# A change to a kernel

A Trainium2 kernel in raw Bass. Each change is traced through the code before it is run; then its result is given, and at the end why.

## The inputs

From the reference program:

~~~python
D_MODEL = 1024
BATCH = 1
SEQ = 256
DEPTH = 2
N_EVEN = (DEPTH + 1) // 2
N_ODD = DEPTH // 2
D_A = D_MODEL // 2
D_B = D_MODEL // 2
CONV_A = 31
CONV_B = 3
D_IN_EVEN = 2 * D_A + 3 * D_B
D_RNN = D_MODEL
RNN_BLOCK = 256
RNN_HEADS = D_RNN // RNN_BLOCK
CONV_C = 4
LRU_C = 8.0
N_EXPERTS = 16
N_EXPERT_GROUPS = 4
EXPERTS_PER_GROUP = N_EXPERTS // N_EXPERT_GROUPS
TOP_K = 2
D_EXPERT = D_MODEL
MOE_BLOCK = 128
LN_EPS = 1e-5
ALPHA = (2.0 * DEPTH) ** 0.25
BETA = (8.0 * DEPTH) ** -0.25
HEAD_DIM = 64
A_HEADS = 4
IDX_HEADS = 8
IDX_DIM = 64
DSA_TOPK_MAX = 256
DSA_IDX_SCALE = (IDX_HEADS ** -0.5) * (IDX_DIM ** -0.5)
B_HEADS = 4
MOBA_BLOCK = 256
MOBA_TOPK = 3
MOBA_Q_CHUNK = 64
C_HEADS = 8
Q_BLOCK = 128
D_FF = 2816
ROPE_THETA = 10000.0
RMS_EPS = 1e-6
A_WIDTH = A_HEADS * HEAD_DIM
B_WIDTH = B_HEADS * HEAD_DIM
C_WIDTH = C_HEADS * HEAD_DIM
MIX_WIDTH = A_WIDTH + B_WIDTH + C_WIDTH
IN_WIDTH = sum(IN_SIZES)
_drawn_inputs = setup_inputs
def setup_inputs(seed=0):
    out = dict(first_inputs(seed))
    for name, value in second_inputs(seed + 1).items():
        if name != "x":
            out[name + "_2"] = value
    return out
def setup_inputs(seed=0):
    import zlib
    import numpy as np
    out = dict(_drawn_inputs(seed))
    spreads = {}
    factors = {'even_a_ln_g': 2.682,
     'even_a_ln_b': 2.754,
     'odd_b_gate_a': 7.209,
     'odd_b_gate_x': 6.414,
     'a_q_norm_2': 6.952,
     'a_k_norm_2': 7.623,
     'b_q_norm_2': 7.714,
     'b_k_norm_2': 7.604,
     'c_q_norm_2': 6.119,
     'c_k_norm_2': 6.311}
    for name, (base, spread) in spreads.items():
        noise = np.random.default_rng([zlib.crc32(name.encode()), seed]).standard_normal(out[name].shape)
        drawn = base * np.exp(spread * noise) if base else spread * noise
        out[name] = __import__('jax').numpy.asarray(drawn.astype(out[name].dtype))
    for name, factor in factors.items():
        out[name] = (out[name] * factor).astype(out[name].dtype)
    return out
~~~

## The kernel

This version passes the check below. Parts that the changes do not touch are left out, as marked.

~~~python
from contextlib import ExitStack
import concourse.bass as bass
from concourse import mybir
ALU = mybir.AluOpType
ACT = mybir.ActivationFunctionType
AX = mybir.AxisListType.X
F32 = mybir.dt.float32
F32R = mybir.dt.float32r
I32 = mybir.dt.int32
P = 128
SEQ = 256
TB = SEQ // P
D = 1024
KC = D // P
SLOT = 2048
RAW_SLOTS = 6
SPLIT_SLOTS = 3
AHEAD = 3
DEPTH = 2
ALPHA = (2.0 * DEPTH) ** 0.25
# ... lines 21 to 23 left out
CONV_A = 31
CONV_B = 3
# ... lines 26 to 34 left out
NE = 16
NG = 4
EPG = NE // NG
CAP = 64
ROUNDS = SEQ // CAP
MOE_ROWS = 4
# ... lines 41 to 46 stand in the diff
MOE_RAW_AT = MOE_OWN_AT + MOE_OWN
MOE_XT_AT = MOE_RAW_AT + RAW_SLOTS // 2
MOE_SLOTS = MOE_XT_AT + 1
D_FF = 2816
FF_COLS = 256
FF_GROUPS = D_FF // FF_COLS
FF_CHUNKS = 3 * FF_GROUPS
X_LAYERS = 5
HD = 64
IN_WIDTH = 3792
IN_COLS = 474
# ... lines 58 to 74 left out
OUT_CHUNKS = KC // 2
# ... lines 76 to 78 left out
C_ODD_OUT = C_ODD_IN + 2 * (2 * D // 512)
C_LAYERS = C_ODD_OUT + OUT_CHUNKS
C_FFN1 = 0
C_MIX_IN = C_FFN1 + FF_CHUNKS
C_MIX_OUT = C_MIX_IN + 2 * IN_GROUPS
C_FFN2 = C_MIX_OUT + KC
# ... lines 85 to 99 left out
class N:
    def __init__(self, base, *terms):
        self.base = base + sum(r * k for r, k in terms if isinstance(r, int))
        self.terms = tuple((r, k) for r, k in terms if not isinstance(r, int))
    def __add__(self, n):
        return N(self.base + n, *self.terms)
    def __sub__(self, n):
        return self + (-n)
    def times(self, m):
        return N(self.base * m, *[(r, k * m) for r, k in self.terms])
    def plus(self, reg, k):
        if isinstance(reg, int):
            return self + reg * k
        return N(self.base, *self.terms, (reg, k))
    @property
    def v(self):
        out = self.base
        for r, k in self.terms:
            out = r * k + out
        return out
# ... lines 120 to 125 left out
def build_program(nc, A, out):
    ctx = ExitStack()
    with ctx:
        base = (nc.sbuf_base + 63) // 64 * 64
        place = [base]
# ... lines 131 to 138 left out
        def sem(name):
            return ctx.enter_context(nc.semaphore(name))
        raw_base = place[0]
        raw = [at(f"raw{i}", [P, SLOT]) for i in range(RAW_SLOTS)]
        split_base = place[0]
        w_hi = [at(f"w_hi{i}", [P, SLOT], F32R) for i in range(SPLIT_SLOTS)]
        w_lo = [at(f"w_lo{i}", [P, SLOT], F32R) for i in range(SPLIT_SLOTS)]
        x = at("x", [P, TB, D])
        xt_base = place[0]
        xT_both = at("xT_both", [P, KC, 2, SEQ], F32R)
        xT_hi, xT_lo = xT_both[:, :, 0], xT_both[:, :, 1]
        ident = at("ident", [P, P])
# ... lines 151 to 167 left out
        onec = at("onec", [P, 1])
        stats = at("stats", [P, TB, 2, 6])
        mv = at("mv", [P, TB, 2])
        std = at("std", [P, TB])
        squares = at("squares", [P, 4])
        rstd = at("rstd", [P, TB])
# ... lines 174 to 179 left out
        count_i = at("count_i", [P, 1], I32)
        region = place[0]
        xp = nc.alloc_sbuf_tensor_at("xp", [P, TB, D], F32, offset=region)
        lng = at("lng", [P, D])
        lnb = at("lnb", [P, D])
        region1 = place[0]
        place[0] = region1
# ... lines 187 to 198 left out
        place[0] = region1
        u_rec = at("u_rec", [P, 2, TB, 512])
        place[0] = region1
# ... lines 202 to 206 left out
        place[0] = at_conv
        lru_r = at("lru_r", [P, KC, SEQ])
        place[0] = after_conv
# ... lines 210 to 213 left out
        place[0] = (nc.sbuf_usable_end - 2 * SLOT * 4) // 32 * 32
        gate_w = [at(f"gate_w{i}", [P, SLOT]) for i in range(2)]
        place[0] = region
        yT = nc.alloc_sbuf_tensor_at("yT", [P, KC, SEQ], F32, offset=region)
        u_gate = at("u_gate", [P, 2, TB, 512])
        place[0] = region1
# ... lines 220 to 225 left out
        heT = at("heT", [P, KC, CAP])
        gated = Y = hid
        raw_xT = nc.alloc_sbuf_tensor_at("raw_xT", [P, KC, SEQ], F32, offset=xt_base)
# ... lines 229 to 234 stand in the diff
        gscore = at("gscore", [P, TB, NG])
        grank = at("grank", [P, TB, NG])
# ... lines 237 to 248 left out
        place[0] = region
# ... lines 250 to 260 left out
        place[0] = region
# ... lines 262 to 264 left out
        QK = at("QK", [P, TB, 2560])
# ... lines 266 to 275 left out
        place[0] = after_qkt
# ... lines 277 to 279 left out
        place[0] = after_qkt
        place[0] = after_mix
# ... lines 282 to 295 left out
        acc = ctx.enter_context(nc.psum_tensor("acc", [P, 4, 512], F32))
        W = ctx.enter_context(nc.psum_tensor("W", [P, 4, 512], F32))
        landed = [sem(f"landed{i}") for i in range(RAW_SLOTS)]
        hi_ready = sem("hi_ready")
        lo_ready = sem("lo_ready")
        used = sem("used")
# ... lines 302 to 304 left out
        ident_ok = sem("ident_ok")
        vec_ps = sem("vec_ps")
        vecs_ok = sem("vecs_ok")
        wr_ok = sem("wr_ok")
        xt_ps, xt_hi_s, xt_lo_s = sem("xt_ps"), sem("xt_hi_s"), sem("xt_lo_s")
        tm_act = sem("tm_act")
        vec_in = sem("vec_in")
        ln_in = sem("ln_in")
        ln_mv, ln_std, ln_rs = sem("ln_mv"), sem("ln_std"), sem("ln_rs")
        ln_acc0, ln_raw, ln_turned, ln_copied = sem("ln_acc0"), sem("ln_raw"), sem("ln_turned"), sem("ln_copied")
        ln_x0 = sem("ln_x0")
        x_ready = sem("x_ready")
        ev = {n: sem("ev_" + n) for n in ("pad", "a", "bx", "tp", "tr", "product", "summed", "conv", "back", "mv", "std", "an", "an_ps", "silu", "done")}
        od = {n: sem("od_" + n) for n in ("pad", "tp", "tr", "xc", "gates_in", "gates", "ri", "nla", "exp", "m2", "sqrt", "done", "sp", "sp2")}
# ... lines 319 to 324 stand in the diff
        mx = {n: sem("mx_" + n) for n in ("in", "sq", "ss", "std", "copied", "blank", "qkp", "qkd", "dup", "qkt", "qkta", "is", "relu",
                                          "bias", "wide", "decay", "decay_sb", "z", "ln", "s", "sb", "p", "t", "te", "o", "at", "cg", "ib")}
        ov = [{n: sem(f"ov{i}_" + n) for n in ("landed", "free", "tensor", "scalar", "vector")} for i in range(DEPTH)]
        stored = sem("stored")
        block = ctx.enter_context(nc.Block())
        def slot_of(c):
            return c.base % RAW_SLOTS
        def split_slot(c):
            return c.base % SPLIT_SLOTS
        def landed_count(c):
            return N(16 * (c.base // RAW_SLOTS + 1), *[(r, 16 * (k // RAW_SLOTS)) for r, k in c.terms])
        def moe_count(layer, m):
            slot = m % MOE_SLOTS
            a_layer = len(range(slot, MOE_LAYER, MOE_SLOTS))
            return 16 * (layer * a_layer + m // MOE_SLOTS + 1)
        def raw_freed(layer, i):
            return ring_freed(layer, MOE_RAW_AT + i // 2)
        def ring_freed(layer, slot):
            return MOE_LAYER * layer + MOE_LAYER - 1 - (MOE_LAYER - 1 - slot) % MOE_SLOTS + 1
# ... lines 344 to 346 left out
        def ov_done(o, step, k):
            engine = next(n for n, steps in OV_STEPS.items() if step in steps)
# ... lines 349 to 356 stand in the diff
            l, i = divmod(call.base - 4, 4)
            return 8 + 20 * l + (0, 4, 12, 16)[i]
        def root_count(call):
            l, i = divmod(call.base, 3)
# ... lines 361 to 378 left out
        def rotate(eng, src_at, dst_at, heads, scratch, between=None):
            w = heads * HD
            src = proj[:, :, src_at:src_at + w].rearrange("p b (h d) -> p b h d", d=HD)
            dst = QK[:, :, dst_at:dst_at + w].rearrange("p b (h d) -> p b h d", d=HD)
# ... lines 383 to 394 left out
        def _(sp):
            def load(c, src, shape, after_moe=None):
# ... lines 397 to 401 left out
                dst = raw[slot_of(c)][:, 0:k * n].rearrange("p (k n) -> p k n", k=k)
# ... lines 403 to 405 left out
            def projection(c0, w, groups, n, first=0, after_moe=None, order=range(KC), whole=0):
                for j in range(first, groups):
                    for half in range(2):
                        i = 2 * j + half
                        if RAW_SLOTS <= i < RAW_SLOTS + whole:
                            sp.wait_ge(used, (c0 + (i - RAW_SLOTS + 1)).v)
# ... lines 412 to 416 left out
            def out_pairs(c0, w, order):
                for i in range(OUT_CHUNKS):
                    load(c0 + i, rows(w, order[2 * i] * P, 2, 0, D), (2, D))
            def fetch(layer, m):
                e, i, q = m // MOE_CHUNKS, m % MOE_CHUNKS // MOE_Q, m % MOE_Q
# ... lines 422 to 428 stand in the diff
                first, second, third = sorted(range(MOE_RAW_AT, MOE_XT_AT), key=last_split)
                sp.wait_ge(lo_ready, last_split(first))
                fetch(layer, first)
                if layer == 0:
                    sp.wait_ge(lo_ready, last_split(second))
                    fetch(layer, second)
                sp.wait_ge(*last_own_free)
                fetch(layer, MOE_RAW_AT - 1)
                if layer:
                    sp.wait_ge(lo_ready, last_split(second))
# ... lines 439 to 441 left out
                sp.wait_ge(*region_free)
# ... lines 443 to 465 left out
            def ffn(c0, l, which):
# ... lines 467 to 469 left out
                def up(w, c, j):
                    src = w[:, bass.ds(j * FF_COLS, FF_COLS)].rearrange("(k p) n -> p k n", p=P)
# ... lines 472 to 475 left out
                def down(c, j):
                    src = wd[bass.ds(j * FF_COLS, FF_COLS), :].rearrange("(k p) n -> p k n", p=P)
# ... lines 478 to 533 left out
        def _(pool):
# ... lines 535 to 543 left out
            for i, names in enumerate(VEC_SETS):
                r = 0
                for name, n in names:
# ... lines 547 to 549 left out
                    src = flat.rearrange("(r c) -> r c", c=P)
# ... lines 551 to 574 left out
            def layer_norm(layer):
                pool.wait_ge(me["ga"], NE * (layer + 1))
                load_ln(2 * layer)
                pool.wait_ge(x_ready, 2 * layer + 2)
                load_ln(2 * layer + 1)
            pool.wait_ge(tm_act, 4)
            g.tensor_tensor(u_even[:, :, 1536:2048], u_even[:, :, 1536:2048], u_even[:, :, 2048:2560],
# ... lines 582 to 591 stand in the diff
                    src = A[name][bass.ds(l, 1)].rearrange("a d -> (a d)").partition_broadcast(P)
                    pool.dma_start(head_gain[:, i, :], src).then_inc(mx["in"], 16)
                for i, name in enumerate(("c_q_norm_2", "c_k_norm_2")):
                    for r in range(2):
                        pool.dma_start(c_gain[r * HD:(r + 1) * HD, i:i + 1], A[name][bass.ds(l, 1)].rearrange("a d -> d a")).then_inc(mx["in"], 16)
                src = A["forget_bias_2"][bass.ds(l, 1)].rearrange("a d -> (a d)").partition_broadcast(P)
                pool.dma_start(fb[:], src).then_inc(mx["in"], 16)
# ... lines 599 to 610 left out
        def _(act):
            s = nc.scalar
            def split(c, cols=SLOT, after_moe=None):
                if after_moe is not None:
                    act.wait_ge(moe_used, MOE_LAYER * (after_moe + 1))
                act.wait_ge(landed[slot_of(c)], landed_count(c).v)
                if c.terms or c.base >= SPLIT_SLOTS:
                    act.wait_ge(used, (c - (SPLIT_SLOTS - 1)).v)
                s.activation(w_hi[split_slot(c)][:, 0:cols], raw[slot_of(c)][:, 0:cols], ACT.Copy).then_inc(hi_ready, 1)
# ... lines 620 to 631 left out
            def layer_norm_router(layer):
# ... lines 633 to 637 left out
                                     W[:, 2 * b + h, :].rearrange("p (k t) -> p k t", k=4), ACT.Copy).then_inc(ln_copied, 1)
                act.drain()
                act.wait_ge(ln_mv, 3 * layer + 1)
# ... lines 641 to 646 stand in the diff
            def upper(q, src):
                s.activation(xT_hi[:, 2 * q:2 * q + 2, :], src.rearrange("p (a t) -> p a t", a=2), ACT.Copy).then_inc(xt_hi_s, 1)
# ... lines 649 to 654 left out
            act.sem_inc(hi_ready, 1)
# ... lines 656 to 667 left out
            def channels(i):
                act.wait_ge(ev["tp"], i + 1)
                for kk in range(2):
                    c = 2 * i + kk
                    dst = (aT[:, c % 4, CONV_A - 1:], bxT[:, c % 4, CONV_B - 1:], bbT[:, c % 4, :])[c // 4]
# ... lines 673 to 765 left out
            def more_rounds(layer):
                o = ov[layer]
                with act.Fori(0, ROUNDS - 1) as r:
                    with act.Fori(0, NE) as e:
                        k = N(0, (r, NE), (e, 1))
                        act.wait_ge(*ov_done(o, "gathered", k))
                        s.activation(xe[0][:, :, 0:CAP], W[:, 3, :].rearrange("p (k t) -> p k t", t=CAP), ACT.Copy).then_inc(o["scalar"], 1)
# ... lines 773 to 777 left out
                        s.activation(gated[:], W[:, 0, :], ACT.Silu).then_inc(o["scalar"], 1)
                        act.wait_ge(o["free"], (k.times(24) + (3 * KC + 1)).v)
                        s.activation(Y[:], W[:, 2, :], ACT.Copy, scale=gslot[:]).then_inc(o["scalar"], 1)
            def whole_copies(b):
                for h in range(2):
                    act.wait_ge(xt_ps, turned_already(N(2)) + 2 * b + h + 1)
# ... lines 784 to 789 stand in the diff
            whole_copies(0)
            split(N(C_ODD_IN + 2))
# ... lines 792 to 794 left out
            for q in range(4):
                s.activation(xT_hi[:, 2 * q:2 * q + 2, :], whole_xT[:, 2 * q:2 * q + 2, :], ACT.Copy).then_inc(xt_hi_s, 1)
            act.wait_ge(od["pad"], 1)
            def columns(j):
                act.wait_ge(used, C_ODD_IN + 2 * j + 2)
                for b in range(TB):
                    dst = (u_rec, u_gate)[j // 2][:, j % 2, b, :]
# ... lines 802 to 848 left out
            gelu(2)
            gelu(3)
# ... lines 851 to 867 stand in the diff
                act.wait_ge(rm["row"], (at0 + 1).v)
                s.activation(root_row[:], acc[:, 0, 0:SEQ], ACT.Copy).then_inc(rm["row_in"], 1)
            def mean_squares(call):
                act.wait_ge(x_ready, (call + X_LAYERS).v)
# ... lines 872 to 874 left out
                s.activation(std[:], squares[:, 0:TB], ACT.Sqrt, bias=rmeps[:]).then_inc(rm["std"], 1)
# ... lines 876 to 878 left out
            def ffn(c0, g0, last):
                def silu(f, n):
# ... lines 881 to 887 stand in the diff
                    for t in range(2):
                        c = (c0 + (2 + 3 * t)).plus(i, 6)
# ... lines 890 to 902 left out
            def mixer(l, c0):
# ... lines 904 to 912 left out
                def evict(j, last=False):
# ... lines 914 to 916 left out
                    for b in range(TB):
                        done = s.activation(proj[:, b, IN_COLS * j:IN_COLS * (j + 1)], W[:, (2 * j + b) % 4, 0:IN_COLS],
# ... lines 919 to 1008 left out
                for k in range(2, KC - 1):
                    split(c0 + (C_MIX_OUT + k + AHEAD), D if k + AHEAD < KC else SLOT)
            for l in range(DEPTH):
                c0 = N(C_LAYERS).plus(l, LAYER_CHUNKS)
                if l == 0:
                    block_root(1, 1)
# ... lines 1015 to 1020 stand in the diff
                    turned(N(5, (l, 4)), gain_of("mix_norm_2", l), b)
                split(c0 + (C_FFN1 + FF_CHUNKS - 1 + AHEAD))
                mean_squares(N(1, (l, 3)))
                mixer(l, c0)
# ... lines 1025 to 1030 stand in the diff
                    root_table()
                    for k in range(AHEAD - 1):
                        split(c0 + (LAYER_CHUNKS + k))
        @block.vector
        def _(dve):
            v = nc.vector
            def rest(c, cols=SLOT):
                dve.wait_ge(hi_ready, (c + 1).v)
                v.tensor_tensor(w_lo[split_slot(c)][:, 0:cols], raw[slot_of(c)][:, 0:cols],
                                w_hi[split_slot(c)][:, 0:cols].bitcast(F32), ALU.subtract).then_inc(lo_ready, 1)
# ... lines 1041 to 1055 left out
            def layer_norm_router(layer, count):
# ... lines 1057 to 1067 left out
                v.drain().then_inc(ln_mv, 1)
                dve.wait_ge(ln_std, 3 * layer + 1)
                v.reciprocal(rstd[:], std[:])
                v.drain()
                v.scalar_tensor_tensor(nmr[:], mv[:, :, 0], -1.0, rstd[:], ALU.mult, ALU.mult)
                v.drain().then_inc(ln_rs, 1)
                wide = [P, TB, NE]
                v.tensor_tensor(router_fix[:], router_sums[:, 0, layer].unsqueeze(1).to_broadcast(wide), nmr[:].unsqueeze(2).to_broadcast(wide), ALU.mult)
# ... lines 1076 to 1101 stand in the diff
            v.memset(onec[:], 1.0)
            v.memset(aT[:, :, 0:CONV_A - 1], 0.0)
            v.memset(bxT[:, :, 0:CONV_B - 1], 0.0)
            v.drain().then_inc(ev["pad"], 1)
            dve.wait_ge(x_in, 16)
            dve.sem_inc(x_ready, 1)
            def lower(q, src, count):
                dve.wait_ge(xt_hi_s, count)
                v.tensor_tensor(xT_lo[:, 2 * q:2 * q + 2, :], src.rearrange("p (a t) -> p a t", a=2), xT_hi[:, 2 * q:2 * q + 2, :].bitcast(F32),
                                ALU.subtract).then_inc(xt_lo_s, 1)
            lower(2, W[:, 2, :], 1)
            lower(3, W[:, 3, :], 2)
            dve.sem_inc(lo_ready, 1)
# ... lines 1115 to 1118 left out
            def convolve(first, last_tap):
                for k in range(first, last_tap):
                    for c in range(4 if k >= CONV_A_PE else 2):
                        tap = vec("even_a_dw", 4 * k + c)
                        src = aT[:, c, k:k + SEQ]
# ... lines 1124 to 1154 left out
            for k in range(CONV_B):
                for c in range(4):
                    tap = vec("even_b_dw", 4 * k + c)
                    src = bxT[:, c, k:k + SEQ]
# ... lines 1159 to 1168 left out
            v.tensor_tensor(xT_lo[:, 4:8, :], cb[:], xT_hi[:, 4:8, :].bitcast(F32), ALU.subtract).then_inc(ev["done"], 1)
# ... lines 1170 to 1191 left out
            v.tensor_tensor(xT_lo[:, 0:4, :], a2[:], xT_hi[:, 0:4, :].bitcast(F32), ALU.subtract).then_inc(ev["done"], 1)
# ... lines 1193 to 1226 left out
            def experts(layer):
                i = layer
                dve.wait_ge(rt["logits"], i + 1)
                wide = [P, TB, NE]
# ... lines 1231 to 1256 left out
                v.scalar_tensor_tensor(pos[:, :, 0:NE], W[:, 1, 0:TB * NE].rearrange("p (b e) -> p b e", b=TB), 1.0, top2[:],
                                       ALU.add, ALU.mult)
                v.tensor_reduce(count_max[:], W[:, 1, TB * NE:(TB + 1) * NE], AX, ALU.max)
                v.drain()
                v.tensor_scalar(pos[:, :, 0:NE], pos[:, :, 0:NE], -1.0, None, ALU.add)
# ... lines 1262 to 1267 stand in the diff
                    v.drain()
                    for b in range(TB):
                        v.scalar_tensor_tensor(x[:, b, :], x[:, b, :], rstd[:, b:b + 1], lnb[:], ALU.mult, ALU.add)
                    v.drain().then_inc(x_ready, 1)
                def pick_tokens(e):
                    for b in range(TB):
                        last = v.tensor_scalar(pick[e % 4][:, b, :], slot_ids[:, 0, :], pos[:, b, e:e + 1], None, ALU.is_equal)
                    last.then_inc(me["pick"], 1)
# ... lines 1276 to 1295 left out
            def more_rounds(layer):
                o = ov[layer]
                dve.wait_ge(me["sc"], NE * (layer + 1))
                with dve.Fori(0, ROUNDS - 1) as r:
                    with dve.Fori(0, NE) as e:
# ... lines 1301 to 1309 left out
                        dve.wait_ge(*ov_done(o, "hidden_turned", k))
                        v.tensor_copy(heT[:].rearrange("p (h k) t -> p k h t", h=2),
# ... lines 1312 to 1319 stand in the diff
            rest(N(C_ODD_IN + 2))
            for q in range(4):
                dve.wait_ge(xt_hi_s, turned_already(N(2)) + q + 1)
                own = slice(2 * q, 2 * q + 2)
                v.tensor_tensor(xT_lo[:, own, :], whole_xT[:, own, :], xT_hi[:, own, :].bitcast(F32), ALU.subtract).then_inc(xt_lo_s, 1)
            def convolve(h):
                for k in range(CONV_C):
                    for c in range(4 * h, 4 * h + 4):
                        tap = vec("odd_c_dw", 8 * k + c)
                        src = xrT[:, c, k:k + SEQ]
# ... lines 1330 to 1341 left out
                v.tensor_tensor(xT_lo[:, own], xc[:, own], xT_hi[:, own].bitcast(F32), ALU.subtract).then_inc(od["done"], 1)
# ... lines 1343 to 1378 left out
            halves_of(4, 2)
            halves_of(6, 2)
# ... lines 1381 to 1389 stand in the diff
                v.scalar_tensor_tensor(x[:, 0, :], sums[:, 0:2, :].rearrange("p a n -> p (a n)"), scale, x[:, 0, :], ALU.mult, ALU.add)
                v.drain().then_inc(rm["x0"], 1)
            def add_second(count, sums=acc):
                scale = half_root[:, 1:2] if sums is acc else 1.0
                dve.wait_ge(used, count.v)
                v.scalar_tensor_tensor(x[:, 1, 0:512], sums[:, 2, :], scale, x[:, 1, 0:512], ALU.mult, ALU.add)
                v.drain().then_inc(rm["x1a"], 1)
                v.scalar_tensor_tensor(x[:, 1, 512:], sums[:, 3, :], scale, x[:, 1, 512:], ALU.mult, ALU.add)
                v.drain().then_inc(x_ready, 1)
            def reciprocal_root(count, blocks):
                dve.wait_ge(rm["std"], count)
                v.reciprocal(rstd[:, blocks], std[:, blocks])
                v.drain().then_inc(rm["rs"], 1)
            def inverse_roots(call):
                dve.wait_ge(rm["std"], root_count(call) + 1)
# ... lines 1405 to 1408 left out
                last.then_inc(rm["xd"], 1)
                v.tensor_scalar(half_root[:], rstd[:], 0.5, None, ALU.mult)
            def turned_x(call, gain):
                scaled(N(4 + 4 * (call.base // 3) + (0, 1, 3)[call.base % 3]), gain)
            def gain_of(name, l):
# ... lines 1414 to 1423 stand in the diff
                def up_sums(f, sm, n):
                    dve.wait_ge(sm, n.v)
                    v.tensor_reduce(up_sum[:, f, :], W[:, 2 * f + 1, :].rearrange("p (h t) -> p t h", h=2), AX, ALU.add)
                    v.drain().then_inc(ff["h"], 1)
                def hidden(parity, f, n):
                    dve.wait_ge(ff["sg"], (n + (f + 1)).v)
                    v.tensor_tensor(hb[:, f, :], up_sum[:, f, :], sg[:, f, :], ALU.mult)
                    v.drain()
                    hi, lo = hT_hi[:, parity, f, :], hT_lo[:, parity, f, :]
                    v.tensor_copy(hi, hb[:, f, :])
                    v.drain()
# ... lines 1435 to 1445 stand in the diff
                group(0, g0, c0, c0 + 3, g0.base // (2 * FF_GROUPS) + 1)
                rest(c0 + 4)
# ... lines 1448 to 1459 left out
            def mixer(l, c0):
# ... lines 1461 to 1469 left out
                def normalise(r, between=None):
# ... lines 1471 to 1475 left out
                    for b in range(TB):
                        heads = proj[:, b, at0:at0 + n * HD]
                        dst = heads if r < 2 else QK[:, b, 1536:2560]
# ... lines 1479 to 1515 left out
                def finish(u):
# ... lines 1517 to 1520 left out
                    for r in range(2):
                        dst = attn[:, b, 256 * grp:256 * (grp + 1)].rearrange("p (a r d) -> p r a d", r=2, d=HD)[:, r]
# ... lines 1523 to 1603 left out
                for u in range(8):
# ... lines 1605 to 1615 left out
                    if u == 7:
                        rest(c0 + (C_MIX_OUT + AHEAD), D)
                    finish(u)
                attention_rests((3,))
                for k in range(1, KC - 2):
                    rest(c0 + (C_MIX_OUT + k + AHEAD), D if k + AHEAD < KC else SLOT)
# ... lines 1622 to 1630 stand in the diff
                ffn(c0 + C_FFN1, N(0, (l, 4 * FF_GROUPS)), False)
                add_first(N(1, (l, 3)))
                turned(N(5, (l, 4)), gain_of("mix_norm_2", l), 0)
# ... lines 1634 to 1652 left out
        def _(pe):
# ... lines 1654 to 1667 left out
            def wait_block(call, b, kc):
                if kc % 2 == 0:
                    pe.wait_ge(xt_lo_s, turned_already(call) + 4 * b + kc // 2 + 1)
            def idle_products(n, bank):
                for _ in range(n):
                    t.matmul(bank.rearrange("p (a k) -> p a k", a=4), zeros[:], zeros[:].unsqueeze(1).to_broadcast([P, 4, P]),
                             start=True, stop=True)
# ... lines 1675 to 1678 left out
            def half_group(c0, j, half, n, turned=None):
# ... lines 1680 to 1683 left out
                hi, lo = w_hi[split_slot(c)], w_lo[split_slot(c)]
# ... lines 1685 to 1691 left out
            def into_acc(c, kn, a_hi, a_lo, first, final, ends=None, midway=None, sums=acc):
                pe.wait_ge(lo_ready, (c + 1).v)
                hi, lo = w_hi[split_slot(c)], w_lo[split_slot(c)]
                steps = [(k, b) for b in range(TB) for k in range(kn)] if final else [(k, b) for k in range(kn) for b in range(TB)]
                for k, b in steps:
                    tok = slice(b * P, (b + 1) * P)
                    st, sp_ = first and k == 0, final and k == kn - 1
                    for n in range(2):
                        cols = slice(k * D + 512 * n, k * D + 512 * (n + 1))
                        t.matmul(sums[:, 2 * b + n, :], a_hi(k)[:, tok], hi[:, cols], start=st, stop=False)
                        t.matmul(sums[:, 2 * b + n, :], a_hi(k)[:, tok], lo[:, cols], start=False, stop=False)
                    for n in range(2):
                        cols = slice(k * D + 512 * n, k * D + 512 * (n + 1))
# ... lines 1705 to 1840 left out
            def experts(layer):
# ... lines 1842 to 1863 left out
                idle_products(6, W[:, 0, :])
                pe.wait_ge(me["pick"], NE * layer + 2)
                pe.wait_ge(me["xp"], layer + 1)
# ... lines 1867 to 1880 stand in the diff
                    tokens = xe[e // 2 % 2][:, :, CAP * (e % 2):CAP * (e % 2 + 1)]
                    for q in range(MOE_Q):
                        pe.wait_ge(me["xe"], NE * layer + 2 * (e // 2) + q + 1)
# ... lines 1884 to 1889 stand in the diff
                        pair = e // 2 + 1
                        pe.wait_ge(me["pick"], NE * layer + 2 * pair + 2)
                        pe.wait_ge(me["xe"], NE * layer + e + 2)
                        gather_pair(pair, e % 2, 3)
# ... lines 1894 to 1904 stand in the diff
                pe.sem_inc(o["free"], 1)
                with pe.Fori(0, ROUNDS - 1) as r:
                    with pe.Fori(0, NE) as e:
                        k = N(0, (r, NE), (e, 1))
                        def row(i, bank, stationary, kc):
# ... lines 1910 to 1952 left out
            def gate_products(h):
                pe.wait_ge(od["xc"], h // 2 + 1)
                for jc in range(2):
# ... lines 1956 to 1958 left out
                    for part in range(2):
                        for ic in range(2):
                            cols = slice((2 * h + ic) * 256 + jc * P, (2 * h + ic) * 256 + (jc + 1) * P)
# ... lines 1962 to 1990 left out
            for i, ready in enumerate((1, 1, 2, 3)):
# ... lines 1992 to 1995 left out
                pe.wait_ge(od["done"], ready)
                into_acc(N(C_ODD_OUT + i), 2, lambda k: xT_hi[:, 2 * i + k, :], lambda k: xT_lo[:, 2 * i + k, :], i == 0, i == OUT_CHUNKS - 1,
# ... lines 1998 to 2003 stand in the diff
                        if first:
                            wait_block(call, 0, kc)
                        cols = slice(kc * FF_COLS + f * P, kc * FF_COLS + (f + 1) * P)
                        wide, narrow = W[:, bank, :], W[:, bank, 0:SEQ]
                        if kc < KC - 1:
                            t.matmul(wide, hi[:, cols], xT_both[:, kc].rearrange("p h t -> p (h t)"), start=(kc == 0), stop=False)
                            t.matmul(narrow, lo[:, cols], xT_hi[:, kc, :], start=False, stop=False)
                        else:
                            t.matmul(narrow, lo[:, cols], xT_hi[:, kc, :], start=False, stop=False)
# ... lines 2013 to 2019 stand in the diff
                            pe.wait_ge(ff["h"], (n + (f + 1 - 2)).v)
                        if f == 0:
                            pe.wait_ge(lo_ready, (c + (i + 1)).v)
                        columns(c + i, f, 2 * f + i, first and f == 0 and i == 0).then_inc(used if f else ff["first"], 1)
                def down(c, parity, n, first, final, midway=None):
                    pe.wait_ge(ff["hT"], n.v)
                    into_acc(c, 2, lambda k: hT_hi[:, parity, k, :], lambda k: hT_lo[:, parity, k, :], first, final, rm["acc0"] if final else None, midway)
                def root_products():
                    pe.wait_ge(rm["xd"], norm_count)
                    for b in range(TB):
                        last = t.matmul(acc[:, 0, b * P:(b + 1) * P], tri[:, P:2 * P], inv_root[:, b, :], start=True, stop=True)
                    last.then_inc(rm["row"], 1)
                after = {4: 0, 7: 2, 8: 3, 11: 5}[call.base]
                if after_mixer(call):
# ... lines 2034 to 2041 stand in the diff
                def group(c, j_par, n, first):
                    up(c, n)
                    down(c + 2, j_par, n, first, False)
# ... lines 2045 to 2050 left out
            def mixer(l, c0):
# ... lines 2052 to 2054 left out
                def first_half(half, b):
                    pe.wait_ge(lo_ready, (c + half + 1).v)
                    hi, lo = w_hi[split_slot(c + half)], w_lo[split_slot(c + half)]
# ... lines 2058 to 2215 left out
def kernel(**inputs):
# ... lines 2217 to 2222 left out
    for name, a in {**inputs, "rope_cos": cos, "rope_sin": sin}.items():
        a = np.ascontiguousarray(a)
        arrays[f"in_{name}"] = a
        A[name] = nc.dram_tensor(f"in_{name}", a.shape, mybir.dt.from_np(a.dtype), kind="ExternalInput").ap()
# ... lines 2227 to 2230 left out
~~~

## The check

Each version is built for the chip and then run in the instruction-level simulator with its race detector on. The run must end, and the outputs must be finite and agree with the reference within bounds. A version can fail by a data race, a semaphore race, a deadlock, NaN or inf, wrong values, a read of memory that it has not written, or a refusal by the build. The simulator fills memory that was never written with NaN and refuses most reads of bytes that still belong to an earlier tile.

## Change 1, to the kernel above

~~~diff
--- before.py
+++ after.py
@@ -41,6 +41,7 @@
 MOE_Q = KC // MOE_ROWS
 MOE_CHUNKS = 3 * MOE_Q
 MOE_LAYER = NE * MOE_CHUNKS
+MOE_BY_ROW = 3
 MOE_OWN = 3
 MOE_SPLIT_AT = 0
 MOE_OWN_AT = MOE_SPLIT_AT + SPLIT_SLOTS
@@ -229,6 +230,7 @@
         prob = at("prob", [P, TB, NE])
         rmax = at("rmax", [P, TB])
         rsum = at("rsum", [P, TB])
+        alpha_ident = nc.alloc_sbuf_tensor_at("alpha_ident", [P, P], F32, offset=place[0])
         cmp = at("cmp", [P, TB * NG, 4, 8])
         rank = at("rank", [P, TB, NE])
         top2 = at("top2", [P, TB, NE])
@@ -319,6 +321,7 @@
         rt = {n: sem("rt_" + n) for n in ("sums", "logits", "max", "exp", "chosen", "ranks", "ready")}
         me = {n: sem("me_" + n) for n in ("xp", "pick", "ga", "xe", "pt", "pte", "sg", "h", "tr", "hT", "y", "sc")}
         moe_landed = [sem(f"moe_landed{i}") for i in range(MOE_SLOTS)]
+        moe_last = [sem(f"moe_last{i}") for i in range(MOE_ROWS - 1)]
         moe_used = sem("moe_used")
         rm = {n: sem("rm_" + n) for n in ("std", "rs", "xd", "acc0", "x0", "x1a", "row", "row_in")}
         ff = {n: sem("ff_" + n) for n in ("first", "gate", "sg", "h", "hT")}
@@ -349,8 +352,10 @@
             steps = OV_STEPS[engine]
             return o[engine], (k.times(len(steps)) + (steps.index(step) + 1)).v
         def crowded(eng, layer):
+            return eng.If(largest(eng, layer) > CAP)
+        def largest(eng, layer):
             eng.wait_ge(rt["ready"], layer + 1)
-            return eng.If(eng.value_load(count_i[0:1, 0:1], min_val=0, max_val=SEQ) > CAP)
+            return eng.value_load(count_i[0:1, 0:1], min_val=0, max_val=SEQ)
         def turned_already(call):
             if call.base < 4:
                 return 2 * call.base
@@ -422,7 +427,11 @@
                 slot = m % MOE_SLOTS
                 dst = moe_ring[slot][:].rearrange("p (k n) -> p k n", k=MOE_ROWS)
                 src = A[("moe_w1", "moe_w3", "moe_w2")[i]][layer, e, MOE_ROWS * P * q:MOE_ROWS * P * (q + 1), :].rearrange("(p k) n -> p k n", k=MOE_ROWS)
-                sp.dma_start(dst, src).then_inc(moe_landed[slot], 16)
+                if m >= MOE_LAYER - MOE_BY_ROW:
+                    for k in range(MOE_ROWS):
+                        sp.dma_start(dst[:, k], src[:, k]).then_inc((moe_last + [moe_landed[slot]])[k], 16)
+                else:
+                    sp.dma_start(dst, src).then_inc(moe_landed[slot], 16)
             def moe(layer, c_end, last_own_free, region_free):
                 def last_split(m):
                     return max(c_end - (c_end - 1 - i) % RAW_SLOTS for i in (2 * (m - MOE_RAW_AT), 2 * (m - MOE_RAW_AT) + 1))
@@ -582,10 +591,6 @@
                             ALU.mult).then_inc(ev["bx"], 1)
             for layer in range(DEPTH):
                 layer_norm(layer)
-            c = N(C_LAYERS)
-            pool.wait_ge(hi_ready, (c + 1).v)
-            g.tensor_tensor(w_lo[split_slot(c)][:], raw[slot_of(c)][:], w_hi[split_slot(c)][:].bitcast(F32),
-                            ALU.subtract).then_inc(lo_ready, 1)
             for l in range(DEPTH):
                 pool.wait_ge(x_ready, (N(X_LAYERS - 1, (l, 3))).v)
                 for i, name in enumerate(("a_q_norm_2", "a_k_norm_2", "b_q_norm_2", "b_k_norm_2")):
@@ -641,6 +646,9 @@
                 s.activation(std[:], mv[:, :, 1], ACT.Sqrt, bias=lneps[:]).then_inc(ln_std, 1)
                 act.wait_ge(ln_rs, layer + 1)
                 s.activation(std[:, 0:1], onec[:], ACT.Exp)
+            def root_table():
+                s.activation(std[:, 0:1], onec[:], ACT.Sqrt)
+                act.drain()
             def block_root(layer, b):
                 act.wait_ge(ln_mv, 3 * layer + b + 2)
                 s.activation(std[:, b:b + 1], mv[:, b, 1:2], ACT.Sqrt, bias=lneps[:]).then_inc(ln_std, 1)
@@ -784,6 +792,7 @@
                     s.activation(whole_xT[:, 4 * h:4 * h + 4, b * P:(b + 1) * P],
                                  acc[:, 2 * b + h, :].rearrange("p (k t) -> p k t", k=4), ACT.Copy).then_inc(ln_copied, 1)
             experts(0)
+            root_table()
             act.sem_inc(hi_ready, 1)
             act.sem_inc(hi_ready, 1)
             block_root(0, 0)
@@ -851,17 +860,17 @@
             split(c + 11)
             layer_norm_router(1)
             experts(1)
+            root_table()
             split(N(C_LAYERS))
             block_root(1, 0)
             split(N(C_LAYERS + 1))
-            def root_table():
-                s.activation(std[:, 0:1], onec[:], ACT.Sqrt)
             def rms(call):
                 act.wait_ge(x_ready, (call + X_LAYERS).v)
                 for b in range(TB):
                     s.activation(square_out[:, b, :], x[:, b, :], ACT.Square, scale=D ** -0.5, accum_out=squares[:, b:b + 1])
                 act.drain()
                 s.activation(std[:], squares[:, 0:TB], ACT.Sqrt, bias=rmeps[:]).then_inc(rm["std"], 2)
+                s.activation(squares[:, 3:4], onec[:], ACT.Silu)
             def turned_x(call, gain):
                 scaled(N(4 + 4 * (call.base // 3) + (0, 1, 3)[call.base % 3]), gain)
             def row_of_roots(at0):
@@ -881,7 +890,6 @@
                     act.wait_ge(ff["gate"], (n + (f + 1)).v)
                     s.activation(sg[:, f, :], gate_sum[:, f, :], ACT.Silu).then_inc(ff["sg"], 1)
                 silu(0, g0)
-                split(c0 + 3)
                 silu(1, g0)
                 split(c0 + 4)
                 with act.Fori(0, (FF_GROUPS - 3) // 2) as i:
@@ -1015,6 +1023,7 @@
                 turned_x(N(0, (l, 3)), gain_of("ffn1_norm_2", l))
                 split(c0 + (AHEAD - 1))
                 rms(N(0, (l, 3)))
+                split(c0 + AHEAD)
                 row_of_roots(N(0, (l, 2)))
                 ffn(c0 + C_FFN1, N(0, (l, 4 * FF_GROUPS)), False)
                 for b in range(TB):
@@ -1025,6 +1034,7 @@
                 turned_x(N(2, (l, 3)), gain_of("ffn2_norm_2", l))
                 split(c0 + (C_MIX_OUT + KC - 1 + AHEAD))
                 rms(N(2, (l, 3)))
+                split(c0 + (C_FFN2 + AHEAD))
                 row_of_roots(N(1, (l, 2)))
                 ffn(c0 + C_FFN2, N(2 * FF_GROUPS, (l, 4 * FF_GROUPS)), True)
                 if l < DEPTH - 1:
@@ -1076,26 +1086,24 @@
                 v.drain()
                 v.tensor_tensor(router_fix[:], router_fix[:], router_sums[:, 1, layer].unsqueeze(1).to_broadcast(wide), ALU.add)
                 v.drain()
-            def norm_block(layer, b, done, between=None):
-                dve.wait_ge(*((me["sc"], NE * (layer + 1)) if b else (ln_acc0, 2 * layer + 2)))
-                v.scalar_tensor_tensor(x[:, b, :], x[:, b, :], ALPHA, acc[:, 2 * b:2 * b + 2, :].rearrange("p a n -> p (a n)"),
-                                       ALU.mult, ALU.add)
-                v.drain()
-                if between is not None:
-                    between()
-                for n in range(2):
-                    v.bn_stats(stats[:, b, n, :], x[:, b, 512 * n:512 * (n + 1)])
-                v.drain()
-                v.bn_aggr(mv[:, b, :], stats[:, b, :, :].rearrange("p a s -> p (a s)"))
-                v.drain().then_inc(ln_mv, 1)
-                if b == 0:
-                    dve.wait_ge(ln_in, 64 * (layer + 1))
-                v.scalar_tensor_tensor(x[:, b, :], x[:, b, :], mv[:, b, 0:1], lng[:], ALU.subtract, ALU.mult)
-                dve.wait_ge(ln_std, 3 * layer + b + 2)
-                v.reciprocal(rstd[:, b:b + 1], std[:, b:b + 1])
-                v.drain()
-                v.scalar_tensor_tensor(x[:, b, :], x[:, b, :], rstd[:, b:b + 1], lnb[:], ALU.mult, ALU.add)
-                v.drain().then_inc(done, 1)
+            def norm_blocks(layer, first, second=x_ready):
+                def sums(b):
+                    return acc[:, 2 * b:2 * b + 2, :].rearrange("p a n -> p (a n)")
+                for b in range(TB):
+                    dve.wait_ge(*((me["sc"], NE * (layer + 1)) if b else (ln_acc0, 2 * layer + 2)))
+                    for n in range(2):
+                        v.bn_stats(stats[:, b, n, :], acc[:, 2 * b + n, :])
+                    v.drain()
+                    v.bn_aggr(mv[:, b, :], stats[:, b, :, :].rearrange("p a s -> p (a s)"))
+                    v.drain().then_inc(ln_mv, 1)
+                dve.wait_ge(ln_in, 64 * (layer + 1))
+                for b, done in ((0, first), (1, second)):
+                    v.scalar_tensor_tensor(x[:, b, :], sums(b), mv[:, b, 0:1], lng[:], ALU.subtract, ALU.mult)
+                    dve.wait_ge(ln_std, 3 * layer + b + 2)
+                    v.reciprocal(rstd[:, b:b + 1], std[:, b:b + 1])
+                    v.drain()
+                    v.scalar_tensor_tensor(x[:, b, :], x[:, b, :], rstd[:, b:b + 1], lnb[:], ALU.mult, ALU.add)
+                    v.drain().then_inc(done, 1)
             v.memset(zeros[:].bitcast(F32), 0.0)
             v.memset(lneps[:], LN_EPS)
             v.memset(rmeps[:], RMS_EPS)
@@ -1262,6 +1270,7 @@
                 v.tensor_copy(count_i[:], count_max[:])
                 v.drain().then_inc(rt["ready"], 1)
                 def normalise_x():
+                    v.tensor_scalar(alpha_ident[:], ident[:], ALPHA, None, ALU.mult)
                     dve.wait_ge(ln_in, 64 * layer + 32)
                     for b in range(TB):
                         v.scalar_tensor_tensor(x[:, b, :], x[:, b, :], mv[:, b, 0:1], lng[:], ALU.subtract, ALU.mult)
@@ -1312,8 +1321,7 @@
                                       W[:, 0, :].rearrange("p (k h t) -> p k h t", h=2, t=CAP)).then_inc(o["vector"], 1)
                         dve.wait_ge(*ov_done(o, "added", k))
             experts(0)
-            norm_block(0, 0, ln_x0)
-            norm_block(0, 1, x_ready)
+            norm_blocks(0, ln_x0)
             v.memset(xrT[:, :, 0:CONV_C - 1], 0.0).then_inc(od["pad"], 1)
             dve.sem_inc(lo_ready, 1)
             dve.sem_inc(lo_ready, 1)
@@ -1381,9 +1389,7 @@
             rest(c + 11)
             layer_norm_router(1, C_ODD_OUT + OUT_CHUNKS)
             experts(1)
-            norm_block(1, 0, rm["x0"])
-            def norm_second():
-                norm_block(1, 1, x_ready)
+            norm_blocks(1, rm["x0"])
             def add_first(call, sums=acc):
                 scale = half_root[:, 0:1] if sums is acc else 1.0
                 dve.wait_ge(rm["acc0"], call.v)
@@ -1414,10 +1420,11 @@
                 a = VEC_AT[name]
                 return lambda k: vecs[:, l * KC + a + k:l * KC + a + k + 1]
             def ffn(c0, g0, last):
-                def gate_sums(f, sm, n, row=None):
+                def gate_sums(f, sm, n, freed=None, row=None):
                     dve.wait_ge(sm, n.v)
                     v.tensor_reduce(gate_sum[:, f, :], W[:, 2 * f, :].rearrange("p (h t) -> p t h", h=2), AX, ALU.add)
                     if row is not None:
+                        rest(freed)
                         dve.wait_ge(rm["row_in"], row)
                     v.drain()
                     v.tensor_tensor(gate_sum[:, f, :], gate_sum[:, f, :], root_row[:], ALU.mult).then_inc(ff["gate"], 1)
@@ -1435,11 +1442,11 @@
                     v.tensor_tensor(lo, hb[:, f, :], hi.bitcast(F32), ALU.subtract)
                     v.drain().then_inc(ff["hT"], 1)
                 def group(parity, n, c, freed=None, row=None):
-                    gate_sums(0, ff["first"], n + 1, row)
+                    gate_sums(0, ff["first"], n + 1, freed, row)
                     up_sums(0, ff["first"], n + 2)
                     hidden(parity, 0, n)
                     gate_sums(1, used, c + 1)
-                    if freed is not None:
+                    if freed is not None and row is None:
                         rest(freed)
                     up_sums(1, used, c + 2)
                     hidden(parity, 1, n)
@@ -1622,9 +1629,8 @@
             for l in range(DEPTH):
                 c0 = N(C_LAYERS).plus(l, LAYER_CHUNKS)
                 if l == 0:
-                    norm_second()
                     turned_x(N(0), gain_of("ffn1_norm_2", l))
-                    dve.wait_ge(lo_ready, (c0 + 1).v)
+                    rest(c0)
                 rest(c0 + 1)
                 rest(c0 + 2)
                 inverse_roots(N(0, (l, 3)))
@@ -1867,14 +1873,24 @@
                 gather_pair(0, 0, 3)
                 gather_pair(0, 1, 2)
                 def chunk(m, bank, stationary, q):
-                    pe.wait_ge(moe_landed[m % MOE_SLOTS], moe_count(layer, m))
                     for k in range(MOE_ROWS):
+                        by_row = MOE_BY_ROW + m - MOE_LAYER
+                        if by_row >= 0 and k < MOE_ROWS - 1:
+                            pe.wait_ge(moe_last[k], 16 * (MOE_BY_ROW * layer + by_row + 1))
+                        elif by_row >= 0 or k == 0:
+                            pe.wait_ge(moe_landed[m % MOE_SLOTS], moe_count(layer, m))
                         last = halves(bank, stationary, MOE_ROWS * q + k, moe_ring[m % MOE_SLOTS], k * D)
                     return last.then_inc(moe_used, 1)
                 def add_expert(e):
                     pe.wait_ge(me["pte"], NE * layer + e + 1)
                     pe.wait_ge(me["y"], NE * layer + e + 1)
                     scatter(me["sc"], first=(e == 0), ends=ln_acc0 if e == NE - 1 else None)
+                def add_residual():
+                    pe.wait_ge(x_ready, 2 * layer + 2)
+                    for b in range(TB):
+                        for n in range(2):
+                            t.matmul(acc[:, 2 * b + n, :], alpha_ident[:], x[:, b, 512 * n:512 * (n + 1)],
+                                     start=False, stop=False, skip_group_check=True)
                 for e in range(NE):
                     one = NE * layer + e + 1
                     m = MOE_CHUNKS * e
@@ -1884,6 +1900,8 @@
                         chunk(m + q, 0, tokens, q)
                         if q == 0 and e:
                             add_expert(e - 1)
+                        if q == 0 and e == NE - 1:
+                            add_residual()
                     for q in range(MOE_Q):
                         chunk(m + MOE_Q + q, 1, tokens, q)
                     if e + 2 < NE:
@@ -1894,11 +1912,13 @@
                     pe.wait_ge(me["h"], one)
                     turn_hidden().then_inc(me["tr"], 1)
                     turn_choice(pick[e % 4], gate[:, :, e:e + 1], 1).then_inc(me["pt"], 1)
+                    if e == NE - 1:
+                        count = largest(pe, layer)
                     pe.wait_ge(me["hT"], one)
                     for q in range(MOE_Q):
                         chunk(m + 2 * MOE_Q + q, 2, heT, q)
                 add_expert(NE - 1)
-                with crowded(pe, layer):
+                with pe.If(count > CAP):
                     more_rounds(layer)
             def more_rounds(layer):
                 o = ov[layer]
@@ -1998,6 +2018,23 @@
                          ln_acc0 if i == OUT_CHUNKS - 1 else None)
             experts(1)
             def ffn(c0, h0, call, norm_count, midway=None):
+                def first_gates(c):
+                    hi, lo = w_hi[split_slot(c)], w_lo[split_slot(c)]
+                    def cols(kc, f):
+                        return slice(kc * FF_COLS + f * P, kc * FF_COLS + (f + 1) * P)
+                    def wide(kc, f):
+                        return t.matmul(W[:, 2 * f, :], hi[:, cols(kc, f)], xT_both[:, kc].rearrange("p h t -> p (h t)"),
+                                        start=(kc == 0), stop=(kc == KC - 1))
+                    for f in range(2):
+                        for kc in range(KC - 1):
+                            if f == 0:
+                                wait_block(call, 0, kc)
+                            wide(kc, f)
+                    pe.wait_ge(lo_ready, (c + 1).v)
+                    for f in range(2):
+                        for kc in range(KC):
+                            t.matmul(W[:, 2 * f, 0:SEQ], lo[:, cols(kc, f)], xT_hi[:, kc, :], start=False, stop=False)
+                        wide(KC - 1, f).then_inc(used if f else ff["first"], 1)
                 def columns(c, f, bank, first=False):
                     hi, lo = w_hi[split_slot(c)], w_lo[split_slot(c)]
                     for kc in range(KC):
@@ -2013,7 +2050,11 @@
                             last = t.matmul(wide, hi[:, cols], xT_both[:, kc].rearrange("p h t -> p (h t)"), start=False, stop=True)
                     return last
                 def up(c, n, first=False):
-                    for f, i in ((0, 0), (1, 0), (0, 1), (1, 1)) if first else ((0, 0), (0, 1), (1, 0), (1, 1)):
+                    order = ((0, 0), (1, 0), (0, 1), (1, 1)) if first else ((0, 0), (0, 1), (1, 0), (1, 1))
+                    if first and call.base == 4:
+                        first_gates(c)
+                        order = order[2:]
+                    for f, i in order:
                         if first and (f, i) == (1, 1):
                             root_products()
                         if i == 0 and not first:
@@ -2034,8 +2075,9 @@
                     idle_products(3, acc[:, 3, :])
                 turn_pairs(call, 0, 2 * [(rm["x0"], after + 1)])
                 if call.base == 4:
-                    idle_products(10, acc[:, 0, :])
+                    idle_products(8, acc[:, 0, :])
                     turn_pairs(call, 1, 2 * [(x_ready, after + X_LAYERS)])
+                    idle_products(3, acc[:, 0, :])
                 else:
                     turn_pairs(call, 1, [(rm["x1a"], after), (x_ready, after + X_LAYERS)])
                 up(c0, h0, True)
~~~

### Trace

1. Hunks in order.
- `MOE_BY_ROW = 3`: a new constant.
- `alpha_ident`: [P, P], placed at `place[0]` with no advance, so it shares bytes with `cmp`.
- `moe_last`: three new semaphores.
- `crowded` is split to give `largest`.
- `fetch`: the last three chunks of a layer go as four DMAs each.
- Pool loses its `rest` of chunk C_LAYERS, with that `lo_ready` increment.
- ACT: `root_table` moves earlier with a drain and is called after both `experts`. `rms` gains a Silu into `squares[:, 3:4]`. `split(c0 + 3)` moves before `row_of_roots`, in both ffns.
- DVE: `norm_blocks` replaces `norm_block`, `alpha_ident` is written, `rest(freed)` moves into `gate_sums`, and `rest(c0)` is added.
- PE: per-row waits in `chunk`, `add_residual` into acc banks 0-3, an early count load, `first_gates` on W banks 0 and 2, and changed idle products on acc bank 0.

2. `alpha_ident` occupies 128*4 = 512 bytes. `cmp` is 8*4*8*4 = 1024 bytes at the same start, so the whole alias lies inside `cmp`. Could ranking overwrite it? `normalise_x` writes it after `v.drain().then_inc(rt["ready"], 1)`, once the ranks are done. Layer 1 ranks only after `norm_blocks(0, ...)` has waited `me["sc"] >= 16`, which comes after PE's reads. Its first PE read waits `x_ready >= 2*layer+2`. The increments are the initial 1, `normalise_x` 2, norm 3, `normalise_x` 4, so that wait includes the drain after the write. Whether another tensor aliases those bytes meanwhile stands in left-out lines.

3. Does `add_residual` accumulate properly? It comes at e=15, q=0, after `add_expert(14)`. Expert 0's scatter opened the groups with `first`, so the acc bits are set. `start=False` adds 1.41421*x to banks 0-3. `add_expert(15)` follows in PE order and raises `ln_acc0`. DVE overwrites x only after `ln_acc0 >= 2*layer+2` and `me["sc"]`, so the read of x precedes its overwrite. The old multiplication by ALPHA is gone, so the residual is counted once.

4. `norm_blocks`: `bn_stats` reads one PSUM bank of 512 fp32. The `scalar_tensor_tensor` has one PSUM tensor and one SBUF tensor, which is legal. `ln_mv` goes 2 and then 3 in layer 0, and ACT's `block_root(0, 0)` needs 2. Could ACT's following `whole_copies(0)` form a cycle? It needs PE's turn of block 0, which needs `ln_x0`. DVE gives that after `ln_std >= 2` alone, before it asks for 3. There is no cycle. In call 4, PE writes acc bank 0 only after waiting `rm["x0"]`, which follows DVE's last read of banks 0 and 1.

5. `first_gates` reads `w_hi` before `lo_ready`. Who orders the write? ACT runs `split(N(C_LAYERS))` before `turned_x`, whose copies raise `xt_hi_s`. DVE's lowering then raises `xt_lo_s`, and PE waits 9, 10, 11, 12 at kc 0, 2, 4, 6. ACT is strict FIFO, so the split is behind that chain. W bank 2 is started only after the f=0 loop, when all four pairs are lowered. The narrow products then wait `lo_ready (c+1)`, now supplied by DVE's `rest(c0)` in place of Pool's. DVE's `turned_x` does not need that count, so there is no cycle.

6. The split move: `split(c0+3)` waits `used >= c0+1`, which PE gives when the (1, 0) gate group ends. Root products come later and do not need chunk 3. DVE `rest(c0+3)` waits `hi_ready >= c0+4`, which ACT issues before the row wait. The later `rest(freed)` is suppressed by `row is None`, so chunk c0+3 is counted once. `root_table` writes `std` after the router's `ln_rs` handshake and drains before `block_root`. The Silu goes to column 3, while `std` reads 0:2.

7. Fetch by rows. MOE_Q=2, MOE_CHUNKS=6, MOE_LAYER=96. MOE_SLOTS = 3+3+3+1 = 10. Chunks 93, 94 and 95 take slots 3, 4 and 5. For k=0 all three do `then_inc(moe_last[0], 16)`, and likewise k=1 and k=2. Row 3 goes to `moe_landed[3]`, `[4]` and `[5]`, one transfer of each in flight. Chunk 92 still uses a single DMA.

8. PE waits at k=0: chunk 93 waits `moe_last[0] >= 16`, chunk 94 waits 32, chunk 95 waits 48; in layer 1 the values are 64, 80, 96. Are the three DMAs serialised against each other? Their slots were last held by chunks 83, 84 and 85. Once those are used, all three can be issued, while PE still has chunks 86 to 92 to go. Nothing printed makes SP wait for chunk 93 to land before issuing 94, and PE's wait for 93 releases neither. So rows 0 of chunks 93, 94 and 95 can be in flight together on one semaphore.

9. Does one SP queue order them? The Trainium skill's DMA page says completion is not FIFO per issuing engine: each of up to 16 engines posts its own +1. With two DMAs in flight on one semaphore, early completions of the later can fill the earlier's count. Example: chunk 93's row has 15 of its 16 increments, and chunk 94's first engine adds one. The value is 16, the wait passes, and 8 partitions of slot 3's row 0 may still be old. The middle count 32 can be filled by chunk 95 in the same way. Even if per-engine order held, the sum over engines would not identify the DMA.

10. Does another wait cover it? For k=0 of chunk 93 the `moe_landed` wait comes only at k=3, after rows 0-2 are multiplied. The ordinary chunks use one semaphore per slot, with the slot's reuse gated, so the mixing is new here. Layer 1's chunk 93 starts from 48, after layer 0 waited 48 in full; its own three transfers mix again.

11. Early `largest(pe, layer)` waits `rt["ready"]`, set long before e=15, and `count_i` is not rewritten in that layer. It closes.

12. Forecast: the residual, normalisation and ffn moves hold on the printed lines. The fault is `moe_last[k]` shared by three DMAs that nothing orders, with intermediate waits 16 and 32. A race detector should report it as a wait that different increments can meet. The doubt is whether it treats transfers of one SP queue as completing in order.

Verdict before the run: it fails with a semaphore race (chance of passing: 36 in 100).

### Result

The version failed with a semaphore race.

~~~text
SemaphoreRace: PE (I-7874) waits for semaphore $189 moe_last0 >= 16, which can be met by SP (I-401) (incremented it to 16) and also by SP (I-411) (incremented it to 48): on hardware the wait may pass after either.
~~~

## Trying a fix

Steps 8 and 9 found it: SP (I-401) and SP (I-411), which raises `moe_last0` to 48, are row 0 of chunks 93 and 95, unordered before PE (I-7874) waits for 16. `moe_last[1]` and `moe_last[2]` repeat the slip. Each chunk and row needs its own semaphore.

~~~diff
--- before.py
+++ after.py
@@ -322,5 +322,5 @@
         me = {n: sem("me_" + n) for n in ("xp", "pick", "ga", "xe", "pt", "pte", "sg", "h", "tr", "hT", "y", "sc")}
         moe_landed = [sem(f"moe_landed{i}") for i in range(MOE_SLOTS)]
-        moe_last = [sem(f"moe_last{i}") for i in range(MOE_ROWS - 1)]
+        moe_last = [[sem(f"moe_last{i}_{k}") for k in range(MOE_ROWS - 1)] for i in range(MOE_BY_ROW)]
         moe_used = sem("moe_used")
         rm = {n: sem("rm_" + n) for n in ("std", "rs", "xd", "acc0", "x0", "x1a", "row", "row_in")}
@@ -430,5 +430,5 @@
                 if m >= MOE_LAYER - MOE_BY_ROW:
                     for k in range(MOE_ROWS):
-                        sp.dma_start(dst[:, k], src[:, k]).then_inc((moe_last + [moe_landed[slot]])[k], 16)
+                        sp.dma_start(dst[:, k], src[:, k]).then_inc((moe_last[m - MOE_LAYER + MOE_BY_ROW] + [moe_landed[slot]])[k], 16)
                 else:
                     sp.dma_start(dst, src).then_inc(moe_landed[slot], 16)
@@ -1877,5 +1877,5 @@
                         by_row = MOE_BY_ROW + m - MOE_LAYER
                         if by_row >= 0 and k < MOE_ROWS - 1:
-                            pe.wait_ge(moe_last[k], 16 * (MOE_BY_ROW * layer + by_row + 1))
+                            pe.wait_ge(moe_last[by_row][k], 16 * (layer + 1))
                         elif by_row >= 0 or k == 0:
                             pe.wait_ge(moe_landed[m % MOE_SLOTS], moe_count(layer, m))
~~~

Each of the nine semaphores receives one transfer per layer, and PE waits for 16 and then 32. Slot reuse holds the second layer's transfer behind the first layer's wait, so no other increment can fill a count. Six more semaphores are allocated; counting up from $189 over the printed names ends near 250 of 256, which leaves little room if the block takes some. A second fault hidden by this one, in `first_gates` or `add_residual`, is the other risk. Chance of passing: 77 in 100.

The patched version passed the check.

The run confirms that nine semaphores end the reported race and fit the build. The patched version was not run on a chip. The patch cures the fault and keeps all three chunks fetched by row; it gives up only six more semaphores. The forecast's hold on slot reuse rests on left-out lines. No printed line repeats the slip. `first_gates` and `add_residual` passed with the rest, neither tested alone.

## Why change 1 failed

The rule rests on the Trainium skill's DMA page: when two DMAs in flight share a semaphore, a wait for less than their full total does not show that either has landed, because early engine completions of one fill the count of the other. Sharing is safe where the later DMA's increments are ordered after the wait, or after the increments that the wait counts, or where the wait is for the full total. Before the change each of these chunks came as one DMA on the semaphore of its own slot. A chip would be exposed too: that page reports stale partitions on trn2 from such sharing. This kernel on a chip is not run.

The trace in hindsight. The forecast was right. Steps 7 to 9 decided it, and they hold. Step 10 correctly added that `moe_landed` is awaited only at k=3 for these chunks. The result settles step 12's doubt: the detector does not take transfers issued by SP as completing in order. The patched version's pass supports the closures on the residual, normalisation and ffn hunks within the simulator, though no run tested them alone. Step 2 left other aliases of `alpha_ident` to left-out lines, and step 5's claim about DVE's `turned_x` rests partly on left-out lines.

To carry over. When one DMA is split into several so that a consumer can start sooner, list every transfer that can be in flight on each new semaphore. If two can be, a wait for an intermediate multiple of 16 identifies neither, even when one engine issued both.
